# A change to a kernel

A Trainium2 kernel in Tile. Each change is traced through the code before it is run; then its result is given, and at the end why.

## The reference

~~~python
import jax, jax.numpy as jnp
from jax import lax
import numpy as np
D_MODEL = 1024
BATCH = 1
SEQ = 1024
DEPTH = 1
DEC_BATCH = 8
DEC_SEQ = 8
PAST_LEN = 8192
PAGE_SIZE = 128
D_MIX = D_MODEL
D_A = D_MIX // 2
A_HEADS = 8
A_HEAD_DIM = D_A // A_HEADS
CHUNK = 128
D_B = D_MIX // 4
CONV_B = 31
D_C = D_MIX - D_A - D_B
CONV_C = 3
D_IN = 2 * D_A + 2 * D_B + 3 * D_C
D_FF = 4 * D_MODEL
EPS = 1e-6
kernel_name = "hybrid_chunkmlp_conformerconv_shortconv_step"
def rmsnorm(x, g):
    xf = x.astype(jnp.float32)
    y = xf * lax.rsqrt(jnp.mean(xf * xf, axis=-1, keepdims=True) + EPS)
    return (y * g.astype(jnp.float32)).astype(x.dtype)
def layernorm(x, g, b):
    xf = x.astype(jnp.float32)
    mu = jnp.mean(xf, axis=-1, keepdims=True)
    var = jnp.mean(jnp.square(xf - mu), axis=-1, keepdims=True)
    y = (xf - mu) * lax.rsqrt(var + EPS)
    return (y * g.astype(jnp.float32) + b.astype(jnp.float32)).astype(x.dtype)
def causal_dwconv(xpad, w):
    return lax.conv_general_dilated(
        xpad, w[:, None, :].astype(xpad.dtype), window_strides=(1,), padding='VALID',
        dimension_numbers=('NWC', 'WIO', 'NWC'), feature_group_count=xpad.shape[-1])
def spatial_prompt(v, ws_tril, bias):
    n, t, _ = v.shape
    vc = v.reshape(n, t // CHUNK, CHUNK, A_HEADS, A_HEAD_DIM)
    mix = jnp.einsum('hts,ncshd->ncthd', ws_tril, vc) + bias.T[None, None, :, :, None]
    return mix.reshape(n, t, D_A)
def spatial_sample(v, ws_tril, bias):
    n, t, _ = v.shape
    p0 = PAST_LEN % CHUNK
    w = ws_tril[:, p0:p0 + t, p0:p0 + t]
    bb = bias[:, p0:p0 + t]
    vh = v.reshape(n, t, A_HEADS, A_HEAD_DIM)
    mix = jnp.einsum('hts,nshd->nthd', w, vh) + bb.T[None, :, :, None]
    return mix.reshape(n, t, D_A)
def mixer_block(h, hist_b, hist_c, spatial_fn, w_in, a_ln_g, a_ln_b, ws_tril, a_bias,
                b_conv_w, b_conv_b, b_ln_g, b_ln_b, c_conv_w, w_out):
    z = h @ w_in
    s = np.cumsum([D_A, D_A, D_B, D_B, D_C, D_C])
    za_u, za_v, zb_a, zb_g, zc_b, zc_c, zc_x = jnp.split(z, list(s), axis=-1)
    u = jax.nn.gelu(za_u)
    v = layernorm(jax.nn.gelu(za_v), a_ln_g, a_ln_b)
    ya = u * spatial_fn(v, ws_tril, a_bias)
    glu = zb_a * jax.nn.sigmoid(zb_g)
    xb = jnp.concatenate([hist_b, glu], axis=1)
    yb = causal_dwconv(xb, b_conv_w) + b_conv_b
    yb = jax.nn.silu(layernorm(yb, b_ln_g, b_ln_b))
    cx = zc_c * zc_x
    xc = jnp.concatenate([hist_c, cx], axis=1)
    yc = zc_b * causal_dwconv(xc, c_conv_w)
    y = jnp.concatenate([ya, yb, yc], axis=-1) @ w_out
    return (y, xb[:, xb.shape[1] - (CONV_B - 1):], xc[:, xc.shape[1] - (CONV_C - 1):], v)
def setup_inputs(seed: int = 0) -> dict:
    key = jax.random.key(seed)
    ks = jax.random.split(key, 24)
    nrm = lambda k, shp, sc: jax.random.normal(k, shp, jnp.float32) * sc
    return {
        "x_prompt": nrm(ks[0], (BATCH, SEQ, D_MODEL), 1.0),
        "x_sample": nrm(ks[1], (DEC_BATCH, DEC_SEQ, D_MODEL), 1.0),
        "state_conv_b": nrm(ks[2], (DEPTH, DEC_BATCH, CONV_B - 1, D_B), 0.5),
        "state_conv_c": nrm(ks[3], (DEPTH, DEC_BATCH, CONV_C - 1, D_C), 0.5),
        "norm1_g": 1.0 + nrm(ks[4], (DEPTH, D_MODEL), 0.02),
        "w_in": nrm(ks[5], (DEPTH, D_MODEL, D_IN), D_MODEL ** -0.5),
        "a_ln_g": 1.0 + nrm(ks[6], (DEPTH, D_A), 0.02),
        "a_ln_b": nrm(ks[7], (DEPTH, D_A), 0.02),
        "a_ws": nrm(ks[8], (DEPTH, A_HEADS, CHUNK, CHUNK), CHUNK ** -0.5),
        "a_bias": 1.0 + nrm(ks[9], (DEPTH, A_HEADS, CHUNK), 0.02),
        "b_conv_w": nrm(ks[10], (DEPTH, CONV_B, D_B), CONV_B ** -0.5),
        "b_conv_b": nrm(ks[11], (DEPTH, D_B), 0.02),
        "b_ln_g": 1.0 + nrm(ks[12], (DEPTH, D_B), 0.02),
        "b_ln_b": nrm(ks[13], (DEPTH, D_B), 0.02),
        "c_conv_w": nrm(ks[14], (DEPTH, CONV_C, D_C), CONV_C ** -0.5),
        "w_out": nrm(ks[15], (DEPTH, D_MIX, D_MODEL), D_MIX ** -0.5),
        "norm2_g": 1.0 + nrm(ks[16], (DEPTH, D_MODEL), 0.02),
        "w_ff1": nrm(ks[17], (DEPTH, D_MODEL, D_FF), D_MODEL ** -0.5),
        "w_ff2": nrm(ks[18], (DEPTH, D_FF, D_MODEL), D_FF ** -0.5),
        "norm_f_g": 1.0 + nrm(ks[19], (D_MODEL,), 0.02),
    }
def reference(x_prompt, x_sample, state_conv_b, state_conv_c, norm1_g, w_in, a_ln_g, a_ln_b,
              a_ws, a_bias, b_conv_w, b_conv_b, b_ln_g, b_ln_b, c_conv_w, w_out, norm2_g,
              w_ff1, w_ff2, norm_f_g):
    xp, xs = x_prompt, x_sample
    cb_p, cc_p, cb_s, cc_s, v_s = [], [], [], [], []
    for l in range(DEPTH):
        ws_tril = jnp.tril(a_ws[l])
        lw = (w_in[l], a_ln_g[l], a_ln_b[l], ws_tril, a_bias[l], b_conv_w[l], b_conv_b[l],
              b_ln_g[l], b_ln_b[l], c_conv_w[l], w_out[l])
        hp = rmsnorm(xp, norm1_g[l])
        zb = jnp.zeros((xp.shape[0], CONV_B - 1, D_B), xp.dtype)
        zc = jnp.zeros((xp.shape[0], CONV_C - 1, D_C), xp.dtype)
        yp, nbp, ncp, _ = mixer_block(hp, zb, zc, spatial_prompt, *lw)
        xp = xp + yp
        hp = rmsnorm(xp, norm2_g[l])
        xp = xp + jnp.square(jax.nn.relu(hp @ w_ff1[l])) @ w_ff2[l]
        hs = rmsnorm(xs, norm1_g[l])
        ys, nbs, ncs, vs = mixer_block(hs, state_conv_b[l], state_conv_c[l], spatial_sample, *lw)
        xs = xs + ys
        hs = rmsnorm(xs, norm2_g[l])
        xs = xs + jnp.square(jax.nn.relu(hs @ w_ff1[l])) @ w_ff2[l]
        cb_p.append(nbp); cc_p.append(ncp); cb_s.append(nbs); cc_s.append(ncs); v_s.append(vs)
    y_prompt = rmsnorm(xp, norm_f_g)
    y_sample = rmsnorm(xs, norm_f_g)
    new_conv_b_prompt = jnp.stack(cb_p)
    new_conv_c_prompt = jnp.stack(cc_p)
    new_conv_b_sample = jnp.stack(cb_s)
    new_conv_c_sample = jnp.stack(cc_s)
    new_chunk_v_sample = jnp.stack(v_s)
    return (y_prompt, y_sample, new_conv_b_prompt, new_conv_c_prompt, new_conv_b_sample, new_conv_c_sample, new_chunk_v_sample)
_first_inputs = setup_inputs
def setup_inputs(seed=0):
    import zlib
    import numpy as np
    out = dict(_first_inputs(seed))
    spreads = {}
    factors = {'a_ln_g': 2.731,
     'a_ln_b': 2.848,
     'a_bias': 7.147,
     'b_conv_b': 5.24,
     'b_ln_g': 8.0,
     'b_ln_b': 8.0,
     'norm2_g': 3.51,
     'norm_f_g': 2.854}
    for name, (base, spread) in spreads.items():
        noise = np.random.default_rng([zlib.crc32(name.encode()), seed]).standard_normal(out[name].shape)
        drawn = base * np.exp(spread * noise) if base else spread * noise
        out[name] = __import__('jax').numpy.asarray(drawn.astype(out[name].dtype))
    for name, factor in factors.items():
        out[name] = (out[name] * factor).astype(out[name].dtype)
    return out
_narrow_inputs = setup_inputs
def setup_inputs(seed=0):
    out = dict(_narrow_inputs(seed))
    wider = {'state_conv_c': 3.03,
     'a_ln_g': 3.07,
     'a_ln_b': 3.07,
     'a_bias': 3.92,
     'b_ln_g': 4.7,
     'b_ln_b': 4.11,
     'norm_f_g': 3.24}
    for name, times in wider.items():
        mean = out[name].mean()
        out[name] = (mean + times * (out[name] - mean)).astype(out[name].dtype)
    return out
_drawn_inputs = setup_inputs
def setup_inputs(seed=0):
    import zlib
    import numpy as np
    out = dict(_drawn_inputs(seed))
    spreads = {}
    factors = {}
    for name, (base, spread) in spreads.items():
        noise = np.random.default_rng([zlib.crc32(name.encode()), seed]).standard_normal(out[name].shape)
        drawn = base * np.exp(spread * noise) if base else spread * noise
        out[name] = __import__('jax').numpy.asarray(drawn.astype(out[name].dtype))
    for name, factor in factors.items():
        out[name] = (out[name] * factor).astype(out[name].dtype)
    return out
~~~

## The kernel

This version passes the check below. Parts that the changes do not touch are left out, as marked.

~~~python
from collections import deque
from contextlib import ExitStack
import concourse.bass as bass
import concourse.tile as tile
from concourse import mybir
from concourse._compat import with_exitstack
F32 = mybir.dt.float32
F32R = mybir.dt.float32r
AF = mybir.ActivationFunctionType
ALU = mybir.AluOpType
AX = mybir.AxisListType
P = 128
NT = 1088
NPR = 1024
CH = [(0, 384), (384, 384), (768, 320)]
KT = 8
# ... lines 17 to 22 stand in the diff
NSEQ = 8
TS = 8
GW = NCB + NPR + NSEQ * (NCB + TS)
XW = NCC + NPR + NSEQ * (NCC + TS)
C_G1, C_G2, C_GF, C_CB, C_LG, C_LB, C_WB, C_WC, C_AB = 0, 8, 16, 24, 26, 28, 30, 92, 98
NPAR = 102
@with_exitstack
def tile_trunk_step(ctx: ExitStack, tc: tile.TileContext, x, w, par, wst, wss, abias, lng, lnb, stb, stc,
                    y, nbp, ncp, nbs, ncs, nvs):
    nc = tc.nc
# ... lines 33 to 46 stand in the diff
    def f(ap):
        return ap.bitcast(F32)
    xr_dram = x.rearrange("(k p) t -> p k t", p=P)
    y_dram = y.rearrange("(k p) t -> p k t", p=P)
    parT = pool.tile([P, NPAR], F32, tag="par", name="parT")
    sp.dma_start(out=parT, in_=par)
    pexp = pool.tile([P, 13], F32, tag="pexp", name="pexp")
    means = pool.tile([P, 2], F32R, tag="means", name="means")
    mean1k = means[:, 0:1].to_broadcast([P, P])
    mean1k_f, mean256_f = (f(means[:, i:i + 1]).to_broadcast([P, P]) for i in range(2))
    rcmp = pool.tile([P, 34], F32, tag="rcmp", name="rcmp")
    rcol = pool.tile([P, 9], F32, tag="rcol", name="rcol")
    def pc(c, i):
        return parT[:, c + i:c + i + 1]
    def halves(a, hi, lo, lo_eng):
        act.activation(out=hi, in_=a, func=AF.Copy)
        lo_eng.tensor_tensor(out=lo, in0=a, in1=f(hi), op=ALU.subtract)
        return hi, lo
    def mean_rows(col, parts):
        n = parts[0].shape[1]
        st = bank()[:, :n]
        for i, a in enumerate(parts):
            pe.matmul(st, col, a, start=i == 0, stop=i == len(parts) - 1)
        return st
    def rstd_half(col, parts, tok, temp=scratch, how=None):
        n = tok[1]
        st = mean_rows(col, parts)
        sc = temp(F32, n)
        dve.transpose(out=sc, in_=st)
        return (how or rstd_pow)(tok, sc)
    def rstd_newton(tok, sc):
        t0, n = tok
        v = sc.rearrange("p (b j) -> p j b", j=32)
        m, r = v[:, 1], v[:, 2]
        y0 = rcmp[:, t0 // 32:(t0 + n) // 32]
        dve.tensor_scalar(out=m, in0=v[:, 0], scalar1=EPS, scalar2=None, op0=ALU.add)
        act.activation(out=r, in_=m, func=AF.Sqrt)
        dve.reciprocal(out=y0, in_=r)
        dve.tensor_tensor(out=r, in0=y0, in1=y0, op=ALU.mult)
        dve.scalar_tensor_tensor(out=r, in0=r, scalar=-0.5, in1=m, op0=ALU.mult, op1=ALU.mult)
        dve.scalar_tensor_tensor(out=y0, in0=r, scalar=1.5, in1=y0, op0=ALU.add, op1=ALU.mult)
    def rstd_pow(tok, sc):
        t0, n = tok
        b0, nb = t0 // 32, n // 32
        rc = rcmp[:, b0:b0 + nb]
        gp.tensor_scalar(out=rc, in0=sc[:, :n].rearrange("p (b j) -> p b j", j=32)[:, :, 0],
                         scalar1=EPS, scalar2=None, op0=ALU.add)
        gp.tensor_tensor(out=rc, in0=rc, in1=pexp[:, :nb], op=ALU.pow)
    def rstd_bcast(tok, out):
        t0, n = tok
        b0, nb = t0 // 32, n // 32
        dve.transpose(out=out.rearrange("p (b j) -> p b j", j=32),
                      in_=rcmp[:, b0:b0 + nb].unsqueeze(2).to_broadcast([P, nb, 32]))
    raws = {}
# ... lines 101 to 107 stand in the diff
        lo = ring.tile([P, 1024], F32R, tag="lo", name=nm("wlo")) if lo_t is None else lo_t
# ... lines 109 to 119 stand in the diff
    xl = [pool.tile([P, NT], F32R, tag=f"al{k}", name=f"xl{k}") for k in range(KT)]
    mix = pool.tile([P, 4, NT], F32, tag="cm", name="mix")
    rb = pool.tile([P, NT], F32, tag="rb", name="rb")
    XR = KT * CM
    bufA = pool.tile([P, 4352], F32, tag="cn", name="bufA")
    bufB = pool.tile([P, 4352], F32, tag="yh", name="bufB")
    bufV = pool.tile([P, 4352], F32R, tag="yl", name="bufV")
    wsS = pool.tile([P, 1088], F32R, tag="v", name="wsS")
    xraw = [bufA[:, :XR].rearrange("p (k t) -> p k t", k=KT), bufB[:, :XR].rearrange("p (k t) -> p k t", k=KT)]
    xraw.append(xraw[0])
# ... lines 130 to 137 left out
    gp.memset(f(ones_r), 1.0)
    gp.memset(f(means[:, 0:1]), 1.0 / 1024)
    gp.memset(f(means[:, 1:2]), 1.0 / 256)
    gp.memset(pexp, -0.5)
    wvh = [pool.tile([P, 1024], F32R, tag=f"yth{i}", name=f"wvh{i}") for i in range(4)]
    wvl = [pool.tile([P, 1024], F32R, tag=f"ytl{i}", name=f"wvl{i}") for i in range(4)]
    def x_load(c, k0, k1):
        t0, n = CH[c]
        sp.dma_start(out=xraw[c][:, k0:k1, :n], in_=xr_dram[:, k0:k1, t0:t0 + n])
    def x_split(c, k):
        t0, n = CH[c]
        src = xraw[c][:, k, :n]
        act.activation(out=xh[k][:, t0:t0 + n], in_=src, func=AF.Copy, scale=pc(C_G1, k))
        dve.scalar_tensor_tensor(out=xl[k][:, t0:t0 + n], in0=src, scalar=pc(C_G1, k),
                                 in1=f(xh[k][:, t0:t0 + n]), op0=ALU.mult, op1=ALU.subtract)
    def x_sq(c, k):
        n = CH[c][1]
        act.activation(out=xraw[c][:, k:k + 2, :n], in_=xraw[c][:, k:k + 2, :n], func=AF.Square)
    def x_sum(c):
        t0, n = CH[c]
        v = xraw[c]
        if c < 2:
            dve.tensor_reduce(out=rb[:, t0:t0 + n], in_=v[:, :, :n].rearrange("p k t -> p t k"), op=ALU.add, axis=AX.X)
            return
        return [lambda a=a, o=o: gp.tensor_tensor(out=o, in0=v[:, 0:a, :n] if a > 1 else v[:, 0, :n],
                                                  in1=v[:, a:2 * a, :n] if a > 1 else v[:, 1, :n], op=ALU.add)
                for a, o in ((4, v[:, 0:4, :n]), (2, v[:, 0:2, :n]), (1, rb[:, t0:t0 + n]))]
    def x_half(c):
        t0, n = CH[c]
# ... lines 167 to 171 left out
    def x_rcol(c):
        t0 = CH[c][0]
        xpow.pop(c)()
        i0, b0 = 3 * c, t0 // 32
# ... lines 176 to 191 left out
    def v_tile(i, mid=None, at=6):
# ... lines 193 to 202 left out
        gp.tensor_scalar(out=t[:, 1:2], in0=t[:, 7:8], scalar1=EPS, scalar2=None, op0=ALU.add)
        gp.tensor_tensor(out=t[:, 1:2], in0=t[:, 1:2], in1=pexp[:, 0:1], op=ALU.pow)
# ... lines 205 to 214 left out
    def v_mix(i):
# ... lines 216 to 229 left out
        else:
            ps = bank()
            wsv = [wsS[64:128, 512 * m:512 * m + 512].rearrange("p (h t) -> p h t", h=8) for m in range(2)]
# ... lines 233 to 247 left out
    for kp in range(4):
        if kp == 0:
            raws[0] = ring.tile([P, 1024], F32, tag="raw", name="wv0")
# ... lines 251 to 258 left out
    wsr = ring.tile([P, 1024], F32, tag="raw", name="wsr")
    sp.dma_start(out=wsr, in_=wst)
    wsr2 = ring.tile([P, 1024], F32, tag="raw", name="wsr2")
    sp.dma_start(out=wsr2[64:128, :512], in_=wss)
    sp.dma_start(out=lngT, in_=lng.partition_broadcast(P))
    raw = raws.pop(0)
# ... lines 265 to 267 left out
        (dve if k else gp).tensor_tensor(out=wvl[0][:, s], in0=raw[:, s], in1=f(wvh[0][:, s]), op=ALU.subtract)
# ... lines 269 to 304 left out
        sp.dma_start(out=abT[64 * h:64 * h + 64], in_=abias[h].partition_broadcast(64))
    sp.dma_start(out=lnbT[64:128], in_=lnb.partition_broadcast(64))
    wv3 = wsr.rearrange("p (h t) -> p h t", h=8)
    gp.affine_select(out=wv3, in_=wv3, pattern=[[0, 8], [1, P]], channel_multiplier=-1, base=0,
                     compare_op=ALU.is_ge, fill=0.0)
    ws3 = wsr2[64:128, :512].rearrange("p (h t) -> p h t", h=8)
    gp.affine_select(out=ws3, in_=ws3, pattern=[[0, 8], [1, 64]], channel_multiplier=-1, base=0,
                     compare_op=ALU.is_ge, fill=0.0)
    act.activation(out=bufV[:, 2048:3072], in_=wsr, func=AF.Copy)
    gp.tensor_tensor(out=bufV[:, 3072:4096], in0=wsr, in1=f(bufV[:, 2048:3072]), op=ALU.subtract)
# ... lines 315 to 318 left out
    gp.tensor_tensor(out=wsS[64:128, 512:1024], in0=wsr2[64:128, :512], in1=f(wsS[64:128, 0:512]), op=ALU.subtract)
# ... lines 320 to 328 left out
    for m in range(2):
        ps = bank()
        pe.matmul(ps, ones_r, bufV[:, 2048 + 512 * m:2560 + 512 * m], start=True, stop=False)
        pe.matmul(ps, ones_r, bufV[:, 3072 + 512 * m:3584 + 512 * m], start=False, stop=True)
        for j in range(2):
            for h in range(2):
                q = slice(64 * h, 64 * h + 64)
                a = abT[q, 2 * m + j]
                dve.scalar_tensor_tensor(out=a, in0=ps[q, P * (2 * j + h):P * (2 * j + h) + P],
                                         scalar=parT[q, C_AB + 2 * m + j:C_AB + 2 * m + j + 1], in1=a,
                                         op0=ALU.mult, op1=ALU.add)
# ... lines 340 to 348 left out
    split(4, dve)
    load(6)
# ... lines 351 to 366 left out
    for c in range(3):
        rstd_bcast(CH[c], rb[:, CH[c][0]:sum(CH[c])])
    bg = deque()
    credit = [0.0]
    def pop(n):
        credit[0] += n
        while credit[0] >= 1:
            credit[0] -= 1
            if bg:
                bg.popleft()()
            if bgs:
                bgs.popleft()()
# ... lines 379 to 387 stand in the diff
        nxt[0] += 1
        if now:
            ahead(j)
        body(wts.pop(j))
    def wsl(wt, k):
        return hl(wt, slice(P * k, P * k + P))
    def xs(c, k):
        t0, n = CH[c]
        return xh[k][:, t0:t0 + n], xl[k][:, t0:t0 + n]
    def in_job(evac, extra=None, npop=0):
        def body(wt):
            for c in range(3):
                t0, n = CH[c]
                ps = bank()
                for k in range(KT):
                    mm3(ps[:, :n], wsl(wt, k), xs(c, k), k == 0, k == KT - 1)
                if extra:
                    extra(c)
                evac(c, ps[:, :n], slice(t0, t0 + n), n)
                pop(npop)
        job(body)
# ... lines 409 to 413 left out
    bgs = deque()
    def g_sl(ft, c):
        t0, n = CH[c]
        m = min(n, NPR - t0)
        out = [(slice(0, m), glu[:, ft, NCB + t0:NCB + t0 + m])]
        if t0 + n > NPR:
            out.append((slice(m, n), glu[:, ft, NCB + NPR:].rearrange("p (n t) -> p n t", n=NSEQ)[:, :, NCB:]))
        return out
    def x_sl(cx, ft, c):
        t0, n = CH[c]
        m = min(n, NPR - t0)
        out = [(slice(0, m), cx[:, ft, NCC + t0:NCC + t0 + m])]
        if t0 + n > NPR:
            out.append((slice(m, n), cx[:, ft, NCC + NPR:].rearrange("p (n t) -> p n t", n=NSEQ)[:, :, NCC:]))
# ... lines 428 to 430 left out
    def conv31(ft):
# ... lines 432 to 434 left out
        def tap(j):
            w, src, d = pc(C_WB, 31 * ft + j), glu[:, ft, j:j + NPR], dst[:, :NPR]
# ... lines 437 to 440 left out
        def tap_s(j):
            w, src = pc(C_WB, 31 * ft + j), smp[:, :, j:j + TS]
# ... lines 443 to 461 left out
    def g_evac(ft):
        def ev(c, ps, s, n):
            sc = scratch()
# ... lines 465 to 474 left out
    ya = [None, None]
    yb = [None, None]
    yc = [None, None]
    def u_evac(ut):
        def ev(c, ps, s, n):
            sc = scratch()
# ... lines 481 to 510 left out
        sp.dma_start(out=seq, in_=buf[:, :, NPR:NPR + hist])
# ... lines 512 to 514 left out
    ya[0] = pool.tile([P, 4, NT], F32R, tag="yh", name="yah")
    ya[1] = pool.tile([P, 4, NT], F32R, tag="yl", name="yal")
# ... lines 517 to 529 left out
        sp.dma_start(out=cx[:, ft, NCC + NPR:].rearrange("p (n t) -> p n t", n=NSEQ)[:, :, :NCC], in_=stcd[:, ft])
    yc[0] = [pool.tile([P, NT], F32R, tag=f"yth{2 + i}", name=f"ych{i}") for i in range(2)]
    yc[1] = [pool.tile([P, NT], F32R, tag=f"ytl{2 + i}", name=f"ycl{i}") for i in range(2)]
    def c_evac(ft):
        def ev(c, ps, s, n):
            sc = scratch()
# ... lines 536 to 554 left out
    def b_evac(ft):
        def ev(c, ps, s, n):
            sc = scratch()
# ... lines 558 to 564 left out
    def ln_steps(c):
        t0, n = CH[c]
        s = slice(t0, t0 + n)
        def a():
            gp.tensor_tensor(out=lnm[:, :n], in0=accs[0][:, s], in1=accs[1][:, s], op=ALU.add)
        def b():
            st = mean_rows(mean256_f, [lnm[:, :n]])
            q = [lnq[:, :n], scratch(F32, n)]
            for ft in range(2):
                dve.tensor_tensor(out=accs[ft][:, s], in0=accs[ft][:, s], in1=st, op=ALU.subtract)
                act.activation(out=q[ft], in_=accs[ft][:, s], func=AF.Square)
            dve.tensor_tensor(out=q[0], in0=q[0], in1=q[1], op=ALU.add)
        def d():
            rstd_half(mean256_f, [lnq[:, :n]], CH[c])
        def e():
            bc = scratch()
            rstd_bcast(CH[c], bc[:, :n])
            for ft in range(2):
                dve.tensor_tensor(out=accs[ft][:, s], in0=accs[ft][:, s], in1=bc[:, :n], op=ALU.mult)
                act.activation(out=accs[ft][:, s], in_=accs[ft][:, s], func=AF.Silu, scale=pc(C_LG, ft),
                               bias=pc(C_LB, ft))
        def g():
            for ft in range(2):
                act.activation(out=yb[0][ft][:, s], in_=accs[ft][:, s], func=AF.Copy)
                dve.tensor_tensor(out=yb[1][ft][:, s], in0=accs[ft][:, s], in1=f(yb[0][ft][:, s]), op=ALU.subtract)
# ... lines 590 to 592 left out
    ln_slots = [[(ln_at.index(k - 2 * c), c) for c in range(3) if k - 2 * c in ln_at] for k in range(10)]
    def ln_slot():
        if ln_slots:
            for i, c in ln_slots.pop(0):
                ln[c][i]()
    for ft in range(2):
        if ft:
            lo_of[0] = dve
            pop(len(bg) + 1)
            credit[0] = 0.0
            bg.extend([lambda: None] * PAD + [ln_slot] * 10)
        rate = 1 if ft else RATE
        in_job(c_evac(ft), npop=rate)
        in_job(cx_evac(ft), npop=rate)
        if ft:
            tails(cx, NCC, ncpd, ncsd)
# ... lines 609 to 618 stand in the diff
        for k in range(4):
# ... lines 620 to 655 stand in the diff
    load(nxt[0] + 3)
# ... lines 657 to 800 stand in the diff
    import numpy as np
    c = np.ascontiguousarray
    x = np.concatenate([i["x_prompt"].reshape(1024, 1024), i["x_sample"].reshape(64, 1024)], 0)
    w_in = i["w_in"][0]
    def cols(m):
        k, n = m.shape
        t = m.reshape(8, 128, n // 128, 128)
        return [t[:, :, j].transpose(1, 0, 2).reshape(128, 1024) for j in range(n // 128)]
    ws = []
    wv = w_in[:, 512:1024].reshape(4, 2, 128, 512)
    ws += [wv[j].transpose(1, 0, 2).reshape(128, 1024) for j in range(4)]
    u, a, g = cols(w_in[:, :512]), cols(w_in[:, 1024:1280]), cols(w_in[:, 1280:1536])
    b, cc, xx = cols(w_in[:, 1536:1792]), cols(w_in[:, 1792:2048]), cols(w_in[:, 2048:2304])
# ... lines 814 to 823 stand in the diff
           pp(i["b_ln_b"][0])]
    for m in (i["b_conv_w"][0], i["c_conv_w"][0]):
        par += [m[:, :128].T, m[:, 128:].T]
    par.append(pp(i["a_ln_b"][0]))
    a_ws = i["a_ws"][0]
    wss = np.zeros((8, 8, 8, 8, 8), np.float32)
    for n in range(8):
        wss[n, :, :, n] = a_ws[:, :8, :8].transpose(2, 0, 1)
    return {
        "x": c(x.T), "w": c(np.stack(ws)), "par": c(np.concatenate(par, 1)),
        "wst": c(a_ws.transpose(2, 0, 1).reshape(128, 1024)), "wss": c(wss.reshape(64, 512)),
        "abias": c(i["a_bias"][0].reshape(4, 2, 128).transpose(1, 0, 2)),
# ... lines 836 to 838 left out
def _unlayout(r):
    y = r["y"].T
    return (y[:1024].reshape(1, 1024, 1024), y[1024:].reshape(8, 8, 1024), r["nbp"].T[None, None],
            r["ncp"].T[None, None], r["nbs"].transpose(1, 2, 0)[None], r["ncs"].transpose(1, 2, 0)[None],
            r["nvs"].reshape(1, 8, 8, 512))
def kernel(**inputs):
# ... lines 845 to 849 left out
    for name, a in _layout({k: np.asarray(v) for k, v in inputs.items()}).items():
        arrays[f"in_{name}"] = a
        args.append(nc.dram_tensor(f"in_{name}", a.shape, mybir.dt.from_np(a.dtype), kind="ExternalInput").ap())
    for name, shape in _OUTS:
        args.append(nc.dram_tensor(f"out_{name}", shape, F32, kind="ExternalOutput").ap())
# ... lines 855 to 857 left out
    return _unlayout({name: r.results[0][f"out_{name}"] for name, _ in _OUTS})
~~~

## The check

Each version is built for the chip and then run in the instruction-level simulator with its race detector on. The run must end, and the outputs must be finite and agree with the reference within bounds. A version can fail by a data race, a semaphore race, a deadlock, NaN or inf, wrong values, a read of memory that it has not written, or a refusal by the build. The simulator fills memory that was never written with NaN and refuses most reads of bytes that still belong to an earlier tile. Tile gives a tile its slot at its first write; tiles of one tag take their slots in the order in which the code first writes them, while other ready work may be reordered; a deadlock over slots is found when the kernel is built.

## Change 1, to the kernel above

~~~diff
--- before.py
+++ after.py
@@ -17,6 +17,9 @@
 CM = 384
 EPS = 1e-6
 RATE = 2.4
+SEQ = list(range(26)) + list(range(18, 26))
+H = 272
+G2 = 2 * H
 PAD = 3
 NCB = 30
 NCC = 2
@@ -33,14 +36,26 @@
     pool = ctx.enter_context(tc.tile_pool(name="main", bufs=1))
     ring = ctx.enter_context(tc.tile_pool(name="ring", bufs=2))
     scr = ctx.enter_context(tc.tile_pool(name="scr", bufs=3))
-    psum = ctx.enter_context(tc.tile_pool(name="psum", bufs=8, space=bass.MemoryType.PSUM))
+    first = ctx.enter_context(ExitStack())
+    psum = first.enter_context(tc.tile_pool(name="psum", bufs=8, space=bass.MemoryType.PSUM))
+    dram = ctx.enter_context(tc.tile_pool(name="dram", bufs=1, space=bass.MemoryType.DRAM))
     ctx.enter_context(tc.manual_schedule())
     act, dve, gp, pe, sp = nc.scalar, nc.vector, nc.gpsimd, nc.tensor, nc.sync
     cnt = [0]
     def nm(s):
         cnt[0] += 1
         return f"{s}_{cnt[0]}"
+    pairs = []
+    def pair(i):
+        return pairs[0].tile([P, 1024], F32, tag=f"pp{i % 4}", name=nm("pp"))
+    turn = [0]
+    at_bank = []
+    def new_pair():
+        turn[0] += 1
+        return pair(turn[0])
     def bank():
+        if pairs:
+            return (pair(at_bank.pop(0)) if at_bank else new_pair())[:, :512]
         return psum.tile([P, 512], F32, tag="mm", name=nm("mm"))
     def scratch(dt=F32, n=CM):
         return scr.tile([P, CM], dt, tag="scr", name=nm("scr"))[:, :n]
@@ -101,7 +116,7 @@
     wts = {}
     def load(i, tag="raw"):
         raws[i] = ring.tile([P, 1024], F32, tag=tag, name=nm("raw"))
-        sp.dma_start(out=raws[i], in_=w[i])
+        sp.dma_start(out=raws[i], in_=w[SEQ[i]])
     def split(i, lo_eng, hi_t=None, lo_t=None):
         raw = raws.pop(i)
         hi = ring.tile([P, 1024], F32R, tag="hi", name=nm("whi")) if hi_t is None else hi_t
@@ -109,11 +124,11 @@
         act.activation(out=hi, in_=raw, func=AF.Copy)
         lo_eng.tensor_tensor(out=lo, in0=raw, in1=f(hi), op=ALU.subtract)
         wts[i] = (hi, lo)
-    def mm3(ps, a, b, first, last):
+    def mm3(ps, a, b, first, last, chain=False):
         (ah, al), (bh, bl) = a, b
-        pe.matmul(ps, ah, bh, start=first, stop=False)
-        pe.matmul(ps, ah, bl, start=False, stop=False)
-        pe.matmul(ps, al, bh, start=False, stop=last)
+        pe.matmul(ps, ah, bh, start=first, stop=False, skip_group_check=chain)
+        pe.matmul(ps, ah, bl, start=False, stop=False, skip_group_check=chain)
+        pe.matmul(ps, al, bh, start=False, stop=last, skip_group_check=chain)
     def hl(t, s):
         return t[0][:, s], t[1][:, s]
     xh = [pool.tile([P, NT], F32R, tag=f"ah{k}", name=f"xh{k}") for k in range(KT)]
@@ -379,9 +394,9 @@
     nxt = [4]
     lo_of = [gp]
     def ahead(j):
-        if j + 1 < 90:
+        if j + 1 < len(SEQ):
             split(j + 1, lo_of[0])
-        if j + 3 < 90:
+        if j + 3 < len(SEQ):
             load(j + 3)
     def job(body, now=True):
         j = nxt[0]
@@ -609,10 +624,11 @@
         in_job(b_evac(ft), npop=rate)
     ysrc = [((ya[0][:, k], ya[1][:, k])) for k in range(4)] + \
            [(yb[0][i], yb[1][i]) for i in range(2)] + [(yc[0][i], yc[1][i]) for i in range(2)]
-    wo2 = [pool.tile([P, 1024], F32R, tag=f"a{m}7", name=f"wo2{m}") for m in "hl"]
-    x2h = [pool.tile([P, NT], F32R, tag=f"ah{k}", name=f"x2h{k}") for k in range(KT - 1)]
-    x2l = [pool.tile([P, NT], F32R, tag=f"al{k}", name=f"x2l{k}") for k in range(KT - 1)]
+    wo2 = [pool.tile([P, NT], F32R, tag=f"a{m}7", name=f"wo2{m}")[:, :1024] for m in "hl"]
     rb2 = pool.tile([P, NT], F32, tag="rb", name="rb2")
+    first.close()
+    pairs.append(ctx.enter_context(tc.tile_pool(name="pairs", bufs=1, space=bass.MemoryType.PSUM)))
+    x2d = dram.tile([KT, P, NT], F32, tag="x2d", name="x2d")
     x2 = []
     def x2_load(tag):
         t = pool.tile([P, 4, NT], F32, tag=tag, name=f"x2_{tag}")
@@ -620,36 +636,85 @@
             a = (4 * len(x2) + k) * P
             sp.dma_start(out=t[:, k], in_=x[a:a + P, :])
         x2.append(t)
-    def out_evac(fo, c, ps):
-        t0, n = CH[c]
-        s = slice(t0, t0 + n)
+    def gs(g):
+        return slice(G2 * g, G2 * g + G2)
+    def both(ps, gr=(0, 1)):
+        return ps.rearrange("p (g t) -> p g t", g=2)[:, gr[0]:gr[-1] + 1, :H]
+    def halfs(a, gr=(0, 1)):
+        return a.rearrange("p (g t) -> p g t", g=2)[:, gr[0]:gr[-1] + 1]
+    def out_part(ps, wt, g, ks, first, last):
+        for h in range(2):
+            t0 = G2 * g + H * h
+            for k in ks:
+                mm3(ps[:, 512 * h:512 * h + H], wsl(wt, k), hl(ysrc[k], slice(t0, t0 + H)),
+                    first and k == ks[0], last and k == ks[-1])
+    def out_evac(fo, g, ps):
+        s = gs(g)
         xx = x2[fo // 4][:, fo % 4, s]
-        dve.tensor_tensor(out=xx, in0=ps, in1=xx, op=ALU.add)
-        act.activation(out=x2h[fo][:, s], in_=xx, func=AF.Copy, scale=pc(C_G2, fo))
-        dve.scalar_tensor_tensor(out=x2l[fo][:, s], in0=xx, scalar=pc(C_G2, fo), in1=f(x2h[fo][:, s]),
-                                 op0=ALU.mult, op1=ALU.subtract)
-        sc = rb2[:, s] if fo == 0 else scratch()[:, :n]
-        gp.tensor_tensor(out=sc, in0=xx, in1=xx, op=ALU.mult)
+        dve.tensor_tensor(out=halfs(xx), in0=both(ps), in1=halfs(xx), op=ALU.add)
+        sc = rb2[:, s] if fo == 0 else vv[0][:, G2 * (fo % 2):G2 * (fo % 2) + G2]
+        act.activation(out=sc, in_=xx, func=AF.Square)
         if fo:
             gp.tensor_tensor(out=rb2[:, s], in0=rb2[:, s], in1=sc, op=ALU.add)
+        sp.dma_start(out=x2d[fo, :, s], in_=xx)
+    npart = {}
+    def norm_half(g):
+        npart[g] = halves(rb2[:, gs(g)], ya[0][:, 0, gs(g)], ya[0][:, 1, gs(g)], dve)
+    def norm_stat(g, i):
+        o, n = ((0, 288), (288, 256))[i]
+        tok = (G2 * g + o, n)
+        rstd_half(mean1k, [a[:, o:o + n] for a in npart[g]], tok, how=rstd_newton)
+        rstd_bcast(tok, rb2[:, tok[0]:tok[0] + n])
+    xops = [[], []]
+    def xop(g, s):
+        return xops[g][s]
+    def y_slots():
+        yt = [pool.tile([P, 4 * NT], F32R, tag=t, name=f"xb_{t}") for t in ("yh", "yl")]
+        xops[1] += [(yt[i][:, o:o + NT], yt[i][:, o + NT:o + 2 * NT]) for i in range(2) for o in (0, 2 * NT)]
+        xops[1] += [tuple(pool.tile([P, NT], F32R, tag=f"yt{m}{i}", name=f"xb{m}{i}") for m in "hl") for i in range(3)]
+    def quart(a):
+        return a.rearrange("p (k t) -> p k t", k=4)
+    def xq(g, kh, th):
+        t0 = G2 * g + H * th
+        return x2[kh][:, :, t0:t0 + H]
+    def x_norm(g, k):
+        xx = x2[k // 4][:, k % 4, gs(g)]
+        dve.scalar_tensor_tensor(out=xx, in0=xx, scalar=pc(C_G2, k), in1=rb2[:, gs(g)], op0=ALU.mult, op1=ALU.mult)
+    def x_plain(g, s, src, lo_eng):
+        hi, lo = xop(g, s)
+        act.activation(out=quart(hi), in_=src, func=AF.Copy)
+        lo_eng.tensor_tensor(out=quart(lo), in0=src, in1=quart(f(hi)), op=ALU.subtract)
+    def x_comb(g, out, a, b, eng):
+        eng.tensor_tensor(out=xq(g, *out), in0=xq(g, *a), in1=xq(g, *b), op=ALU.subtract)
+    def x_ops(g):
+        return [lambda: [x_norm(g, k) for k in (0, 1)], lambda: [x_norm(g, k) for k in (2, 3)],
+                lambda: x_plain(g, 0, xq(g, 0, 0), dve),
+                lambda: [x_norm(g, k) for k in (4, 5)], lambda: [x_norm(g, k) for k in (6, 7)],
+                lambda: x_plain(g, 1, xq(g, 1, 0), dve),
+                lambda: x_comb(g, (0, 0), (0, 1), (0, 0), dve),
+                lambda: x_plain(g, 5, xq(g, 1, 1), gp),
+                lambda: x_comb(g, (0, 1), (1, 1), (0, 1), gp),
+                lambda: x_comb(g, (1, 1), (1, 1), (0, 0), dve),
+                lambda: x_plain(g, 2, xq(g, 1, 1), dve),
+                lambda: x_plain(g, 3, xq(g, 0, 0), dve),
+                lambda: x_comb(g, (1, 0), (1, 0), (1, 1), gp),
+                lambda: x_plain(g, 4, xq(g, 0, 1), dve),
+                lambda: x_plain(g, 6, xq(g, 1, 0), dve)]
     x2_load("cm")
     held = []
-    def out_part(ps, wt, c, ks, first, last):
-        t0, n = CH[c]
-        for k in ks:
-            mm3(ps[:, :n], wsl(wt, k), hl(ysrc[k], slice(t0, t0 + n)), first and k == ks[0], last and k == ks[-1])
+    vv = []
     def out_first(wt):
-        for c in range(3):
-            ps = bank()
-            out_part(ps, wt, c, [0, 1, 2, 3, 6, 7], True, False)
-            held.append((wt, c, ps))
-            pop(1)
-    def out_job(fo):
+        ps = new_pair()
+        out_part(ps, wt, 0, [0, 1, 2, 3, 6, 7], True, False)
+        held.append((wt, ps))
+        pop(3)
+    def out_job(fo, g, hook=None):
         def body(wt):
-            for c in range(3):
-                ps = bank()
-                out_part(ps, wt, c, range(KT), True, True)
-                out_evac(fo, c, ps[:, :CH[c][1]])
+            ps = new_pair()
+            out_part(ps, wt, g, range(KT), True, True)
+            out_evac(fo, g, ps)
+            if hook:
+                hook()
         return body
     job(out_first)
     split(nxt[0] + 1, dve, *wo2)
@@ -657,144 +722,291 @@
     job(out_first, now=False)
     pop(len(bg))
     x2_load("cn")
-    for i, (wt, c, ps) in enumerate(held):
-        out_part(ps, wt, c, [4, 5], False, True)
-        out_evac(i // 3, c, ps[:, :CH[c][1]])
-    job(out_job(2))
-    x2h.append(pool.tile([P, NT], F32R, tag="ah7", name="x2h7"))
-    x2l.append(pool.tile([P, NT], F32R, tag="al7", name="x2l7"))
-    for fo in range(3, KT):
-        job(out_job(fo))
-    gh = pool.tile([P, 4, NT], F32R, tag="yh", name="gh")
-    gl = pool.tile([P, 4, NT], F32R, tag="yl", name="gl")
-    sqh = pool.tile([P, NT], F32R, tag="yth0", name="sqh")
-    sql = pool.tile([P, NT], F32R, tag="ytl0", name="sql")
-    def ff1_evac(j, c, ps):
-        t0, n = CH[c]
-        s = slice(t0, t0 + n)
-        r = scratch(F32, n)
-        dve.scalar_tensor_tensor(out=r, in0=ps[:, :n], scalar=0.0, in1=rb2[:, s], op0=ALU.max, op1=ALU.mult)
-        act.activation(out=gh[:, j, s], in_=r, func=AF.Square)
-        gp.tensor_tensor(out=r, in0=r, in1=r, op=ALU.mult)
-        return lambda: dve.tensor_tensor(out=gl[:, j, s], in0=r, in1=f(gh[:, j, s]), op=ALU.subtract)
-    def x2s(c, k):
-        t0, n = CH[c]
-        return x2h[k][:, t0:t0 + n], x2l[k][:, t0:t0 + n]
-    def ff1_job(j, k_outer=False, hook=None):
-        def body(wt):
-            if k_outer:
-                ps = [bank() for _ in range(3)]
-                for k in range(KT):
-                    for c in range(3):
-                        mm3(ps[c][:, :CH[c][1]], wsl(wt, k), x2s(c, k), k == 0, k == KT - 1)
-                    if k == 0:
-                        parts = [halves(rb2[:, t0:t0 + n], sqh[:, t0:t0 + n], sql[:, t0:t0 + n], gp) for t0, n in CH]
-                    if k == 6:
-                        for c in range(3):
-                            rstd_half(mean1k, parts[c], CH[c], how=rstd_newton)
-                lo = []
-                for c in range(3):
-                    rstd_bcast(CH[c], rb2[:, CH[c][0]:sum(CH[c])])
-                    lo.append(ff1_evac(j, c, ps[c]))
-                for op in lo:
-                    op()
-                return
-            for c in range(3):
-                ps = bank()
-                for k in range(KT):
-                    mm3(ps[:, :CH[c][1]], wsl(wt, k), x2s(c, k), k == 0, k == KT - 1)
-                ff1_evac(j, c, ps)()
-                if hook:
-                    hook(c)
-        return body
-    def ff2_unit(wt, fo, tok, mid=None):
-        t0, n = tok
-        ps = bank()
-        for k in range(4):
-            if k == 2 and mid:
-                mid()
-            a = 256 * k + P * (fo % 2)
-            mm3(ps[:, :n], hl(wt, slice(a, a + P)), (gh[:, k, t0:t0 + n], gl[:, k, t0:t0 + n]), k == 0, k == 3)
-        xx = x2[fo // 4][:, fo % 4, t0:t0 + n]
-        dve.tensor_tensor(out=xx, in0=ps[:, :n], in1=xx, op=ALU.add)
-        return xx
-    def ff2_job(q):
-        def body(wt):
-            for fo in (2 * q, 2 * q + 1):
-                for c in range(3):
-                    ff2_unit(wt, fo, CH[c])
-        return body
-    for b in range(8):
-        for j in range(4):
-            if b == 7 and j == 3:
-                break
-            job(ff1_job(j, b == 0 and j == 0))
-        if b < 7:
-            for q in range(4):
-                job(ff2_job(q))
-    j = nxt[0]
-    w2 = []
-    def w2_split(i):
-        ht = pool.tile([P, 1024], F32R, tag=f"yth{i}", name=f"w2h{i}")
-        lt = pool.tile([P, 1024], F32R, tag=f"ytl{i}", name=f"w2l{i}")
-        if j + 1 + i not in raws:
-            load(j + 1 + i)
-        split(j + 1 + i, dve, ht, lt)
-        w2.append((ht, lt))
-    w2_split(0)
-    ff1_job(3, hook=lambda c: w2_split(c + 1))(wts.pop(j))
-    fin = pool.tile([P, NT], F32, tag="rb", name="fin")
-    CF = [(0, 384), (384, 416), (800, 288)]
-    ntmp = [0]
-    def tmp(dt, n):
-        ntmp[0] += 1
-        return pool.tile([P, 416], dt, tag=f"al{ntmp[0] % 8}", name=nm("tmp"))[:, :n]
-    def finish(c, fo, eng, q):
-        t0, n = CF[c]
-        s = slice(t0, t0 + n)
-        xx = x2[fo // 4][:, fo % 4, s]
-        eng.tensor_tensor(out=xx, in0=xx, in1=fin[:, s], op=ALU.mult)
-        q.dma_start(out=y_dram[:, fo, s], in_=xx)
-    last = bank()
-    def sum_part(i, a):
-        pe.matmul(last[:, :CF[2][1]], mean1k_f, a, start=i == 0, stop=i == 3)
-    for c in range(3):
-        t0, n = CF[c]
-        s = slice(t0, t0 + n)
-        sqs = {}
-        def early():
-            sum_part(0, fin[:, s])
-            sum_part(1, sqs[5])
-        for fo in range(KT):
-            xx = ff2_unit(w2[fo // 2], fo, CF[c], early if c == 2 and fo == 7 else None)
-            sqs[fo] = sc = fin[:, s] if fo == 0 else tmp(F32, n)
-            act.activation(out=sc, in_=xx, func=AF.Square)
-            if fo and (c < 2 or fo < 5):
-                gp.tensor_tensor(out=fin[:, s], in0=fin[:, s], in1=sc, op=ALU.add)
-            if c < 2 or fo < 6:
-                act.activation(out=xx, in_=xx, func=AF.Copy, scale=pc(C_GF, fo))
-            if c and fo == 0:
-                m = CF[c - 1][1]
-                parts = halves(fin[:, t0 - m:t0], tmp(F32R, m), tmp(F32R, m), gp)
-            if c and fo == 2:
-                rstd_half(mean1k, parts, CF[c - 1], tmp, rstd_newton)
-            if c and fo == 4:
-                rstd_bcast(CF[c - 1], fin[:, CF[c - 1][0]:t0])
-            if c and fo >= 4:
-                i = fo - 4
-                finish(c - 1, 2 * i, dve, sp)
-                finish(c - 1, 2 * i + 1, dve, sp)
-    sum_part(2, sqs[6])
-    sum_part(3, sqs[7])
-    for fo in (6, 7):
-        xx = x2[1][:, fo % 4, s]
+    vv.append(pool.tile([P, NT], F32, tag="v", name="vv"))
+    for i, (wt, ps) in enumerate(held):
+        out_part(ps, wt, 0, [4, 5], False, True)
+        out_evac(i, 0, ps)
+    for fo in range(2, KT):
+        job(out_job(fo, 0))
+    todo = deque([lambda: norm_half(0), lambda: None, lambda: None, lambda: (norm_stat(0, 0), norm_stat(0, 1))])
+    xops[0] += [tuple(pool.tile([P, NT], F32R, tag=f"a{m}{i}", name=f"xa{m}{i}") for m in "hl") for i in range(7)]
+    todo.extend(x_ops(0))
+    def some(n):
+        for _ in range(n):
+            if todo:
+                todo.popleft()()
+    for fo in range(KT - 2):
+        job(out_job(fo, 1, lambda: some(3)))
+    gd = [dram.tile([7, P, G2], F32, tag=f"gd{p}", name=f"gd{p}") for p in range(16)]
+    wraw = [None, None]
+    wslot = list(wo2)
+    stemp = [None]
+    UNITS = 32
+    def unit_load(u):
+        for i in range(2):
+            sp.dma_start(out=wraw[u % 2][i], in_=w[26 + 2 * u + i])
+    def wop(u, s):
+        v = wslot[s] if u < UNITS - 1 else last_slot(s)
+        return v[:, :512], v[:, 512:]
+    def prep(u, s):
+        a1, a2 = wraw[u % 2]
+        a11, a12, a21, a22 = a1[:, :512], a1[:, 512:], a2[:, :512], a2[:, 512:]
+        hi, lo = wop(u, s)
+        s2 = stemp[0]
+        if s == 2:
+            dve.tensor_tensor(out=a21, in0=a11, in1=a21, op=ALU.subtract)
+            dve.tensor_tensor(out=s2, in0=a22, in1=a21, op=ALU.subtract)
+        if s == 3:
+            dve.tensor_tensor(out=a11, in0=s2, in1=a11, op=ALU.add)
+            dve.tensor_tensor(out=a12, in0=a12, in1=s2, op=ALU.subtract)
+        src = [a11, a12, s2, a11, a21, a12, a22][s]
+        act.activation(out=hi, in_=src, func=AF.Copy)
+        dve.tensor_tensor(out=lo, in0=src, in1=f(hi), op=ALU.subtract)
+        if s == 6 and u + 2 < UNITS:
+            unit_load(u + 2)
+    ST = [0, 2, 4, 6, 8, 10, 12, 14, 1, 3, 5, 9, 11, 13, 15]
+    stn = [0]
+    def x2_slot(i):
+        return x2[i // 8].rearrange("p k t -> p (k t)")[:, G2 * (i % 8):G2 * (i % 8) + G2]
+    def stage_slot():
+        stn[0] += 1
+        return x2_slot(ST[(stn[0] - 1) % 15])
+    banks = {}
+    stg = {}
+    def ps_of(u, name):
+        if (u, name) not in banks:
+            banks[u, name] = pair(3 * u + "abc".index(name))
+        return banks[u, name]
+    CHAIN = ["a", "c", "a", "b", "a", "b", "a"]
+    OPENS = [True, True, False, True, False, False, False]
+    def ff1_mm(u, s, gr):
+        hi, lo = wop(u, s)
+        ps = ps_of(u, CHAIN[s])
+        for g in gr:
+            xh_, xl_ = xop(g, s)
+            for k in range(4):
+                c, t = slice(128 * k, 128 * k + 128), slice(H * k, H * k + H)
+                mm3(ps[:, 512 * g:512 * g + H], (hi[:, c], lo[:, c]), (xh_[:, t], xl_[:, t]),
+                    OPENS[s] and k == 0, k == 3, not OPENS[s])
+    def ff1_out(u, s, gr):
+        ps = both(ps_of(u, CHAIN[s]), gr)
+        def slot(name):
+            if (u, name) not in stg:
+                stg[u, name] = stage_slot()
+            return stg[u, name], halfs(stg[u, name], gr)
+        def square(name, add):
+            c = slot(name)[1]
+            dve.tensor_tensor(out=c, in0=ps, in1=slot(add)[1], op=ALU.add)
+            dve.scalar_tensor_tensor(out=c, in0=c, scalar=0.0, in1=c, op0=ALU.max, op1=ALU.mult)
+        def spill(name, i):
+            c = slice(H * gr[0], H * gr[-1] + H)
+            sp.dma_start(out=gd[u][i][:, c], in_=slot(name)[0][:, c])
+        if s == 0:
+            act.activation(out=slot("p0")[1], in_=ps, func=AF.Copy)
+        elif s == 1:
+            square("g11", "p0")
+            spill("g11", 0)
+        elif s == 2:
+            act.activation(out=slot("u2")[1], in_=ps, func=AF.Copy)
+        elif s == 3:
+            act.activation(out=slot("p3")[1], in_=ps, func=AF.Copy)
+        elif s == 4:
+            square("g22", "p3")
+            spill("g22", 5)
+        elif s == 5:
+            square("g12", "u2")
+            g12, g11, g22, t1, t2 = (slot(n)[1] for n in ("g12", "g11", "g22", "t1", "t2"))
+            gp.tensor_tensor(out=t1, in0=g12, in1=g11, op=ALU.subtract)
+            gp.tensor_tensor(out=t2, in0=g22, in1=t1, op=ALU.subtract)
+            gp.tensor_tensor(out=g12, in0=g22, in1=g12, op=ALU.subtract)
+            spill("t1", 3)
+            spill("t2", 2)
+            spill("g12", 4)
+        else:
+            g21, t2 = slot("g21")[1], slot("t2")[1]
+            act.activation(out=g21, in_=ps, func=AF.Relu)
+            gp.tensor_tensor(out=g21, in0=g21, in1=g21, op=ALU.mult)
+            spill("g21", 1)
+            gp.tensor_tensor(out=t2, in0=g21, in1=t2, op=ALU.subtract)
+            spill("t2", 6)
+    GS = []
+    def g_slots():
+        GS.extend(xops[1][:2])
+        for i in range(2, 7):
+            GS.extend((xops[0][i], xops[1][i]))
+    def gop(b, s):
+        return GS[(7 * b + s) % 12]
+    def last_slot(s):
+        return GS[(8, 8, 9, 9, 10, 10, 11)[s]][(0, 1, 0, 1, 0, 1, 0)[s]][:, :1024]
+    def g_load(b, s):
+        lo = f(gop(b, s)[1])
+        for i in range(2):
+            sp.dma_start(out=lo[:, G2 * i:G2 * i + G2], in_=gd[2 * b + i][s])
+    def g_split(b, s, lo_eng):
+        hi, lo = gop(b, s)
+        act.activation(out=hi, in_=f(lo), func=AF.Copy)
+        lo_eng.tensor_tensor(out=lo, in0=f(lo), in1=f(hi), op=ALU.subtract)
+    acc0 = []
+    def acc_new():
+        acc0.extend(pool.tile([P, NT], F32, tag=t, name=f"acc_{t}") for t in ("ah0", "al0", "ah1", "al1"))
+    def acc(fo):
+        return acc0[fo] if fo < 4 else x2[1][:, fo - 4]
+    TAGS = {"a": 0, "c": 2, "b": 2}
+    def ps2(u, q, name, g0):
+        key = (u, q, name, g0)
+        if key not in banks:
+            i = (2 * (u % 2) + TAGS[name] + q) % 4
+            banks[key] = pair(i), i
+        return banks[key][0]
+    def ff2_mm(u, s, q, gr):
+        b = (u - 16) // 2
+        hi, lo = wop(u, s)
+        gh, gl = gop(b, s)
+        ps = ps2(u, q, CHAIN[s], gr[0] if len(gr) == 1 else 0)
+        for g in gr:
+            for i in range(2):
+                c, t = slice(128 * (2 * i + q), 128 * (2 * i + q) + 128), slice(G2 * i + H * g, G2 * i + H * g + H)
+                mm3(ps[:, 512 * g:512 * g + H], (hi[:, c], lo[:, c]), (gh[:, t], gl[:, t]), OPENS[s] and i == 0, i == 1, not OPENS[s])
+    TO = [(0, 0), (0, 0), (0, 1), (1, 1), (1, 1), (0, 1), (1, 0)]
+    NEW = [True, False, True, True, False, False, True]
+    def ff2_out(u, s, q, gr):
+        i, th = TO[s]
+        ps = both(ps2(u, q, CHAIN[s], gr[0] if len(gr) == 1 else 0), gr)
+        a = acc(2 * (u % 2) + q + 4 * i).rearrange("p (g h t) -> p h g t", g=2, h=2)[:, th, gr[0]:gr[-1] + 1]
+        if u < 18 and NEW[s]:
+            act.activation(out=a, in_=ps, func=AF.Copy)
+        else:
+            dve.tensor_tensor(out=a, in0=ps, in1=a, op=ALU.add)
+    steps = [(0, s, (g,)) for g in range(2) for s in range(7)]
+    steps += [(u, s, (0, 1)) for u in range(1, UNITS - 2) for s in range(7)]
+    steps += [(u, s, (g,)) for g in range(2) for u in (UNITS - 2, UNITS - 1) for s in range(7)]
+    first_use, last_use = {}, {}
+    for i, (u, s, gr) in enumerate(steps):
+        first_use.setdefault((u, s), i)
+        last_use[u, s] = i
+    beside = {}
+    def at(i, job_):
+        beside.setdefault(i, []).append(job_)
+    LEAD = 4
+    when = {}
+    for u in range(UNITS):
+        for s in range(7):
+            if u == 0:
+                i = -1
+            else:
+                before = (u - 1, s) if u < UNITS - 1 else (UNITS - 3, (2, 2, 3, 3, 4, 4, 5)[s])
+                i = max(last_use[before] + 1, first_use[u, s] - LEAD)
+            when[u, s] = max(i, when.get((u, s - 1), when.get((u - 1, 6), -1)))
+            if when[u, s] >= 0:
+                at(when[u, s], lambda u=u, s=s: prep(u, s))
+    free = [0, 1, 2, 2, 3, 3, 4]
+    for s in range(7):
+        i = last_use[15, free[s]]
+        at(i + 1, lambda s=s: g_load(0, s))
+        at(i + 3 if s < 6 else i + 2, lambda s=s: g_split(0, s, gp if s % 2 else dve))
+    for b in range(1, 8):
+        i0 = first_use[14 + 2 * b, 0]
+        for s in range(7):
+            li = i0 + (1 + s if s < 5 else s + 4)
+            at(li, lambda b=b, s=s: g_load(b, s))
+            at(i0 + (5, 6, 8, 9, 11, 12, 13)[s], lambda b=b, s=s: g_split(b, s, gp))
+    for fo in range(8):
+        at(first_use[19 + fo, 0], lambda fo=fo: gp.dma_start(out=acc(fo), in_=x2d[fo], accum_op=ALU.add))
+    fin = [None]
+    tmps = [0]
+    def tmp():
+        tmps[0] += 1
+        return x2_slot(tmps[0] % 8)
+    def fin_sq(g, fo):
+        xx = acc(fo)[:, gs(g)]
+        sc = fin[0][:, gs(g)] if fo == 0 else tmp()
+        act.activation(out=sc, in_=xx, func=AF.Square)
+        if fo:
+            (gp if g == 0 else dve).tensor_tensor(out=fin[0][:, gs(g)], in0=fin[0][:, gs(g)], in1=sc, op=ALU.add)
         act.activation(out=xx, in_=xx, func=AF.Copy, scale=pc(C_GF, fo))
-    tr = tmp(F32, n)
-    dve.transpose(out=tr, in_=last[:, :n])
-    rstd_newton(CF[2], tr)
-    rstd_bcast(CF[2], fin[:, s])
+    def fin_half(g):
+        npart[g] = halves(fin[0][:, gs(g)], *(v[:, gs(g)] for v in GS[0]), gp if g == 0 else dve)
+    def fin_stat(g, i):
+        o, n = ((0, 288), (288, 256))[i]
+        tok = (G2 * g + o, n)
+        rstd_half(mean1k, [a[:, o:o + n] for a in npart[g]], tok, how=rstd_newton)
+        rstd_bcast(tok, fin[0][:, tok[0]:tok[0] + n])
+    def fin_out(g, fo, eng, q):
+        xx = acc(fo)[:, gs(g)]
+        eng.tensor_tensor(out=xx, in0=xx, in1=fin[0][:, gs(g)], op=ALU.mult)
+        q.dma_start(out=y_dram[:, fo, gs(g)], in_=xx)
+    e0 = first_use[UNITS - 1, 6] + 1
+    for k, fos in enumerate(((0, 1), (4, 5), (2, 3), (6, 7))):
+        at((e0 - 7, e0 - 6, e0, e0)[k], lambda fos=fos: [fin_sq(0, fo) for fo in fos])
+    def fin_stats0():
+        at_bank.extend(banks[UNITS - 2, q, "c", 1][1] for q in range(2))
+        fin_stat(0, 0)
+        fin_stat(0, 1)
+    at(e0 + 1, lambda: fin_half(0))
+    at(e0 + 2, fin_stats0)
+    for fo in range(8):
+        at(e0 + 5 + fo, lambda fo=fo: fin_out(0, fo, gp, sp))
+    at(e0 + 8, lambda: [fin_sq(1, fo) for fo in (0, 1)])
+    at(e0 + 9, lambda: [fin_sq(1, fo) for fo in (4, 5)])
+    def run(i):
+        u, s, gr = steps[i]
+        if u < 16:
+            ff1_mm(u, s, gr)
+        else:
+            for q in range(2):
+                ff2_mm(u, s, q, gr)
+        for job_ in beside.pop(i, []):
+            job_()
+        if u < 16:
+            ff1_out(u, s, gr)
+        else:
+            for q in range(2):
+                ff2_out(u, s, q, gr)
+    def begin():
+        wraw[0] = [ring.tile([P, 1024], F32, tag="raw", name=f"wraw{i}") for i in range(2)]
+        unit_load(0)
+        prep(0, 0)
+        prep(0, 1)
+        some(2)
+    job(out_job(KT - 2, 1, begin))
+    job(out_job(KT - 1, 1, lambda: some(len(todo))))
+    for i in range(2):
+        wslot.append(ring.tile([P, 1024], F32R, tag="hi", name=f"wsh{i}"))
+        wslot.append(ring.tile([P, 1024], F32R, tag="lo", name=f"wsl{i}"))
+    stemp[0] = vv[0][:, 0:512]
+    for s in range(2, 6):
+        prep(0, s)
+    wslot.append(pool.tile([P, NT], F32R, tag="v", name="wsv")[:, :1024])
+    prep(0, 6)
+    stemp[0] = x2_slot(7)[:, :512]
+    y_slots()
+    wraw[1] = [pool.tile([P, NT], F32, tag=f"yt{m}3", name=f"wrawo{m}")[:, :1024] for m in "hl"]
+    g_slots()
+    unit_load(1)
+    todo.extend(x_ops(1))
+    for i in range(len(steps)):
+        if i == 1:
+            norm_half(1)
+        if i == 2:
+            at_bank.extend((3, 3))
+            norm_stat(1, 0)
+            norm_stat(1, 1)
+        if 2 <= i < 7:
+            some(3)
+        if i == first_use[16, 0]:
+            acc_new()
+        if i == first_use[UNITS - 2, 0]:
+            fin[0] = pool.tile([P, NT], F32, tag="rb", name="fin")
+        run(i)
+    fin_sq(1, 2)
+    fin_sq(1, 3)
+    fin_sq(1, 6)
+    fin_sq(1, 7)
+    fin_half(1)
+    fin_stat(1, 0)
+    fin_stat(1, 1)
     for fo in range(KT):
-        finish(2, fo, gp if fo % 3 == 2 else dve, act if fo % 2 else sp)
+        fin_out(1, fo, gp if fo % 3 == 2 else dve, act if fo % 2 else sp)
 _OUTS = [("y", (1024, NT)), ("nbp", (256, 30)), ("ncp", (256, 2)), ("nbs", (256, 8, 30)), ("ncs", (256, 8, 2)),
          ("nvs", (64, 512))]
 def _layout(i):
@@ -814,10 +1026,12 @@
     ws += [g[0], a[0], g[1], a[1]] + u + [cc[0], xx[0], b[0], cc[1], xx[1], b[1]]
     ws += cols(i["w_out"][0])
     f1 = cols(i["w_ff1"][0])
-    w2 = i["w_ff2"][0].reshape(8, 4, 128, 4, 256)
-    for blk in range(8):
-        ws += f1[4 * blk:4 * blk + 4]
-        ws += [w2[blk, :, :, q].transpose(1, 0, 2).reshape(128, 1024) for q in range(4)]
+    for j in range(16):
+        ws += f1[2 * j:2 * j + 2]
+    w2 = i["w_ff2"][0].reshape(8, 2, 2, 128, 2, 2, 2, 128)
+    for b in range(8):
+        for h in range(2):
+            ws += [w2[b, :, :, :, o, h].transpose(2, 1, 0, 3, 4).reshape(128, 1024) for o in range(2)]
     def pp(v):
         return v.reshape(-1, 128).T
     par = [pp(i["norm1_g"][0]), pp(i["norm2_g"][0]), pp(i["norm_f_g"]), pp(i["b_conv_b"][0]), pp(i["b_ln_g"][0]),
~~~

### Trace

1. Hunks in order.
 - Constants: `SEQ` (34 entries), `H`=272, `G2`=544.
 - Pools: `psum` moves into the stack `first`; a DRAM pool is added. `bank()` later serves halves of `pair` tiles, tags pp0..pp3, [128,1024] F32.
 - `load` indexes `w[SEQ[i]]`; `mm3` gains `chain`; `ahead` is bounded by 34.
 - Output projection: x2h/x2l go, `wo2` widens, `first.close()`, `pairs`, `x2d`. It runs by token group g (544 columns) with `x_ops` building seven operands.
 - FF1 and FF2 become seven-product 2x2 block schemes over 32 units, spilling through DRAM `gd`; the final norm is rewritten.
 - `_layout` reorders the FF weights.

2. PSUM space. A pair is 4096 B, two banks; four tags at bufs=1 take all 8 banks after `first.close()`. `both(ps)` views 2x512 and keeps 272. Matmuls write `512*g:512*g+H`, so none crosses a bank.

3. Weight indices. The printed list gives 4+4+4+6=18 tiles, then 8 for w_out (18..25). `SEQ` replays 18..25, so jobs 26..33 are the group 1 outputs. `out_first` twice, 6 jobs for g=0 and 8 for g=1 end at job 33. Units read `w[26 + 2 * u + i]`: u=31 gives 88 and 89, the last of 90.

4. Can the held pairs wedge the rotation? `out_first` takes pp1; `pop(3)` may run LN steps that call `bank()`; the second takes the next tag. By job 18 nine pops have consumed three pads and six of ten LN slots. The remaining slots hold steps 4.. of c=1 and 2.. of c=2. `ln_at` is left out, but step d of the last chunk is among the likely remaining bank users, which leaves at most four tags taken before `held` is drained. Printed lines show no wrap onto pp1.

5. Slot handovers.
 - `wo2` keeps ah7/al7 and becomes `wslot[0..1]`; its weight was consumed at fo=2, g=0.
 - `xops[0]` takes ah0..ah6, whose xh/xl users ended with the in-jobs.
 - `begin` takes both "raw" buffers: `ahead(32)` has already split 33, and no load follows.
 - ring "hi"/"lo" get two new tiles each after job 33's body.
 - "v": `vv` last serves as `stemp` in prep(0,3); `wsv` is first written in prep(0,6). No later read of `vv` exists.
 - "yh"/"yl": `ya` serves `norm_half(1)` at i=1 and `norm_stat` at i=2; `x_plain(1,0)` first writes the new tile after that, within `some(3)`.
In the handovers listed here, no successor is written before its predecessor's last use.

6. `norm_half(0)` writes `ya[0][:, 0, gs(0)]` during group 1's outputs. Those read columns 544..1087; group 0 reads are earlier in code. Its statistics use tokens (0,288),(288,256), and 544/32=17, so `rcmp` slices are exact; n fits the 384-wide scratch.

7. Algebra of `prep`: a21:=A11-A21=S3; s2=A22-S3=S2; a11:=S2+A11=S1; a12:=A12-S2=S4. Sources by s: A11, A12, S2, S1, S3, S4, A22. Each in-place change follows the use of the original (s=0,1 precede s=2,3). `x_comb`: T1=B12-B11, T3=B22-B12, T2=B22-T1, then B21-T2. `x_plain(g,5)` copies B22 before it changes, and slot 1 copies B21 before. Products pair correctly, the last with its sign turned, which suits an addition on chain a.

8. Chains. `CHAIN` a,c,a,b,a,b,a with openings at s=0,1,3. p0 is copied before s=2 adds; g11=c+p0; u2 is copied; p3 is copied; g22=a+p3; g12=b+u2; g21=a. That is the Winograd assembly. First start flags clear only their own bank, since each g has one. A mid-chain read is a synchronised partial read, which the Trainium skill's PSUM page allows. Matmuls that reopen a stopped group carry `skip_group_check`.

9. FF1 tags: u=0 a/b/c = 0,1,2; u=1 = 3,0,1; u=2 = 2,3,0. u=1's c on pp1 begins at s=1 after u=0's b was read at s=5; u=1's b on pp0 begins after u=0's s=6. Norm statistics at i=2 use `(3,3)`, which unit 0 leaves free.

10. Staging over live x2. Slots are 544 columns; even ones are group 0 columns. Unit 0 names nine slots: p0..t2 take 0,2,..,14, and g21 takes slot 1, a group 1 column. Is x2 group 1 still needed? g21 is first made at i=6; `some(3)` at i=2..6 has issued all 15 `x_ops(1)` before `run(6)`. Slot 7 (`stemp`) is next written by prep(1,2) at step 12. Group 1's first matmul, step 7, finds every operand written.

11. Prep timing: for u=1, last_use[0,0]=7 and first_use=14, so step 10+s; a later unit gives first_use-4, after last_use+1. Every prep stands in code before its matmul and after the slot's last reader. `unit_load(u+2)` follows s=6.

12. Spills: indices 0..6 = g11, g21, T2, T1, T3, g22, g21-T2, the seven B operands in s order. T2 is spilled before being overwritten.

13. FF2 weights: reshape (b,p,kh,128,o,h,q,128), transposed to (128,kh,p,q,128); columns kh*512+p*256+q*128 match `128 * (2 * i + q)`. Output 4o+2h+q matches `acc(2 * (u % 2) + q + 4 * i)`. `TO` and `NEW` initialise all four quadrants in u=16,17.

14. GS ring of 12, seven per block. Block b+1's s=5,6 land on block b's s=0,1, last read at i0+7 and i0+8; loads at i0+9 and i0+10, splits at i0+12 and i0+13, first use i0+14. Block 0's loads follow the `free` operands of unit 15 by one step; s=6 loads beside (15,5), splits beside (15,6). Block 7 holds slots 1..7, so `last_slot` (8..11) and GS[0] are free then.

15. FF2 tags: even a=0,1, c and b=2,3; odd reversed. c is read at s=1 before b opens. Split last units key by g0. `fin_stats0` at e0+2 finds `banks[30,q,"c",1]`, created at e0+1; b opens at e0+3.

16. Residual: the gpsimd accumulate from `x2d` lands from u=19, after initialisation in 16..17; accumulate is allowed on that queue only, and Tile orders it with the acc adds. `x2d` was written before `x_norm` scaled xx.

17. Final norm: group 0's fo 0,1,4,5 complete with u=30 at e0-8, squared at e0-7/e0-6; the rest at e0. `tmp` uses x2[0] slots, whose last `stemp` use, prep(31,3), is at e0-8. Group 1's halves run at e0+8 and after the loop. Gpsimd operands are all SBUF.

18. Space: no SBUF tag grows beyond 1088 or 4352 columns already printed; `tmp` tiles vanish.

19. Weighing: no fault was found. The riskiest access is g21's stage slot 1 over live x2 group 1 data, closed by `if 2 <= i < 7: some(3)`. Remaining doubt lies in the left-out `ln_at`, early closing of `first`, and numeric margin of the block scheme, where fp32 halves keep errors small. The forecast is a pass.

Verdict before the run: it passes the check (chance of passing: 80 in 100).

### Result

The version passed the check. It also gave the right result on a Trainium2 chip.

## Why change 1 passed

A near version gave wrong values:

~~~text
output 0 (1, 1024, 1024): relative error 4.864e-01 (under 2e-2 is asked for); farthest at (0, 59, 984): 12.560456275939941 for 0.5662915706634521
output 1 (8, 8, 1024): relative error 1.611e-06 (under 2e-2 is asked for); farthest at (1, 5, 267): 7.011784553527832 for 7.0118088722229
output 2 (1, 1, 30, 256): relative error 6.716e-07 (under 2e-2 is asked for); farthest at (0, 0, 16, 129): -1.5212597846984863 for -1.5212570428848267
output 3 (1, 1, 2, 256): relative error 8.227e-07 (under 2e-2 is asked for); farthest at (0, 0, 1, 84): -3.2463865280151367 for -3.246381998062134
[cut]
~~~

From that version to this one:

~~~diff
--- before.py
+++ after.py
@@ -800,6 +800,6 @@
             dve.scalar_tensor_tensor(out=c, in0=c, scalar=0.0, in1=c, op0=ALU.max, op1=ALU.mult)
         def spill(name, i):
-            if gr[-1]:
-                sp.dma_start(out=gd[u][i], in_=slot(name)[0])
+            c = slice(H * gr[0], H * gr[-1] + H)
+            sp.dma_start(out=gd[u][i][:, c], in_=slot(name)[0][:, c])
         if s == 0:
             act.activation(out=slot("p0")[1], in_=ps, func=AF.Copy)
~~~

The easiest break is the T2 operand of unit 0. Of the FF1 units, which alone spill, only the first runs by group, `steps = [(0, s, (g,)) for g in range(2) for s in range(7)]`, so group 0 finishes all seven products before group 1 starts. T2 is computed at s=5 and sent by `spill("t2", 2)`; at s=6 `gp.tensor_tensor(out=t2, in0=g21, in1=t2, op=ALU.subtract)` replaces it in place.

In this version `c = slice(H * gr[0], H * gr[-1] + H)` sends each group's columns in its own step, so columns 0..271 of `gd[0][2]` leave as T2. The near version spilled only `if gr[-1]`, the whole slot at once. Group 0's half waited until group 1's s=5, step 12, although step 6 had already turned it into g21-T2.

The message fits: output 0 is wrong at token 59, in group 0 (tokens 0..543). Output 1, tokens 1024 and up, is in group 1 and right to 1.611e-06. By `TO`, the chain carries product 2 into (0,1), (1,1) and (1,0); token 59, feature 984 lies in (1,0). The values are finite and every access is ordered, so only the comparison shows it. The rule comes from the code.

The trace in hindsight. The forecast was right. Step 12 decides it: "T2 is spilled before being overwritten". True, but it did not run unit 0's two groups, where the column slice matters; step 19 named the g21 stage slot as the riskiest access.

Step 17 is false in "Group 1's halves run at e0+8 and after the loop": `fin_half(1)` runs only after the loop; at e0+8 and e0+9 run `fin_sq` for fo 0, 1 and 4, 5.

Step 4 rested on the left-out `ln_at`: "the likely remaining bank users" is a guess. The pass settles that no slot deadlock follows there, that `first.close()` is accepted, and that the block scheme's error stays in bounds, the three doubts of step 19.

To carry over. When a staged tile is updated in place after being written out, and one trip handles its columns in parts, run the parts by hand and check that each part's copy is issued before that part's update.
